# A change to a kernel

A Trainium2 kernel in Tile. Each change is traced through the code before it is run; then its result is given, and at the end why.

## The inputs

From the reference program:

~~~python
D_MODEL = 1024
BATCH = 1
SEQ = 256
DEPTH = 2
N_HEADS = 16
HEAD_DIM = D_MODEL // N_HEADS
D_FF = 4 * D_MODEL
N_A_LAYERS = DEPTH // 2
N_B_LAYERS = DEPTH - N_A_LAYERS
MOBA_BLOCK = 256
MOBA_TOPK = 3
MOBA_Q_CHUNK = 16
FOX_Q_BLOCK = 128
RMS_EPS = 1e-6
NEG_INF = -1e30
DEPTH_2 = 1
EXPAND = 2
D_MIX = EXPAND * D_MODEL
D_SSD = D_MIX // 2
D_MLA = D_MIX - D_SSD
SSD_HEAD_DIM = 64
SSD_HEADS = D_SSD // SSD_HEAD_DIM
SSD_GROUPS = 2
SSD_HPG = SSD_HEADS // SSD_GROUPS
SSD_STATE = 128
CONV_WIDTH = 4
CHUNK = 128
MLA_HEADS = 8
QK_NOPE = 64
QK_ROPE = 32
QK_DIM = QK_NOPE + QK_ROPE
V_HEAD = D_MLA // MLA_HEADS
Q_LORA = 384
KV_LORA = 256
ROPE_THETA = 10000.0
Q_BLOCK = 128
D_FF_2 = 2816
N_MOD = 9
EPS = 1e-6
D_CONV = D_SSD + 2 * SSD_GROUPS * SSD_STATE
IN_WIDTHS = (D_SSD, D_SSD, SSD_GROUPS * SSD_STATE, SSD_GROUPS * SSD_STATE,
             SSD_HEADS, Q_LORA, KV_LORA, QK_ROPE)
D_IN_PROJ = sum(IN_WIDTHS)
IN_SPLITS = tuple(int(v) for v in np.cumsum(IN_WIDTHS)[:-1])
def setup_inputs(seed=0):
    out = dict(first_inputs(seed))
    for name, value in second_inputs(seed + 1).items():
        if name != "x":
            out[name + "_2"] = value
    return out
def setup_inputs(seed=0):
    import zlib
    import numpy as np
    out = dict(_drawn_inputs(seed))
    spreads = {}
    factors = {'attn_norm': 8.0,
     'kv_norm': 8.0,
     'mlp_norm': 3.275,
     'final_norm': 2.708,
     'conv_b_2': 7.442,
     'd_skip_2': 7.442,
     'ssd_norm_w_2': 3.302,
     'q_norm_w_2': 8.0,
     'kv_norm_w_2': 3.142,
     'mla_norm_w_2': 3.257,
     'norm_ffn2_2': 3.438}
    for name, (base, spread) in spreads.items():
        noise = np.random.default_rng([zlib.crc32(name.encode()), seed]).standard_normal(out[name].shape)
        drawn = base * np.exp(spread * noise) if base else spread * noise
        out[name] = __import__('jax').numpy.asarray(drawn.astype(out[name].dtype))
    for name, factor in factors.items():
        out[name] = (out[name] * factor).astype(out[name].dtype)
    return out
~~~

## The kernel

This version passes the check below. Parts that the changes do not touch are left out, as marked.

~~~python
import math
from contextlib import ExitStack
import concourse.bass as bass
import concourse.tile as tile
from concourse import mybir
from concourse._compat import with_exitstack
from concourse.bass_isa import ReduceOp
F32 = mybir.dt.float32
F32R = mybir.dt.float32r
I32 = mybir.dt.int32
AF = mybir.ActivationFunctionType
OP = mybir.AluOpType
AX = mybir.AxisListType
S = 256
D = 1024
H = 16
NEG = -1e30
EPS = 1e-6
TP = 128
F2 = 2816
D_CONV = 1536
INV_FREQ = [10000.0 ** (-i / 16.0) for i in range(16)]
@with_exitstack
def kernel_body(ctx: ExitStack, tc: tile.TileContext, a: dict, out: bass.AP):
    nc = tc.nc
    PE, ACT, DVE, POOL = nc.tensor, nc.scalar, nc.vector, nc.gpsimd
    def pool(name, bufs, **kw):
        return ctx.enter_context(tc.tile_pool(name=name, bufs=bufs, **kw))
    WB, RB = 5, 5
    const = pool("const", 1)
    rawp = pool("rawp", RB)
    whp = pool("whp", WB)
    res = pool("res", 1)
    b4 = pool("b4", 6)
    s2 = pool("s2", 3)
    adap = pool("adap", 2)
    tiny = pool("tiny", 24)
    trp = pool("trp", 4)
    cbp = pool("cbp", 3)
    dram = pool("dram", 1, space=bass.MemoryType.DRAM)
    psa = pool("psa", 4, space=bass.MemoryType.PSUM)
    psm = pool("psm", 4, space=bass.MemoryType.PSUM)
    ctx.enter_context(tc.manual_schedule())
    def acc_ps(shape=(TP, 512)):
        return psa.tile(list(shape), F32, tag="acc", name="acc")
    def mm_ps(shape=(TP, 512)):
        return psm.tile(list(shape), F32, tag="mm", name="mm")
    BUFS = {"x": 4, "q": 12, "m": 10, "ra": 3, "rb": 6, "pr": 3, "pT": 4, "gm": 3, "rr": 1}
    def sb(tag, shape=(TP, 512), dt=F32, name=None):
        return s2.tile(list(shape), dt, tag=tag, name=name or tag, bufs=BUFS[tag])
    def big(shape=(TP, D), name="b"):
        return b4.tile(list(shape), F32, tag="b", name=name)
    def tt(shape, name="t", dt=F32):
        return tiny.tile(list(shape), dt, tag="t", name=name)
    def f(ap):
        return ap.bitcast(F32)
    def tok(t):
        return slice(t * TP, (t + 1) * TP)
    def cols(s):
        return slice(s * 512, (s + 1) * 512)
    sides = []
    def start(gen):
        s = [gen, 1]
        sides.append(s)
        return s
    def advance(s):
        try:
            s[1] = next(s[0]) or 1
        except StopIteration:
            sides.remove(s)
    def tick():
        for s in list(sides):
            s[1] -= 1
            if s[1] <= 0:
                advance(s)
    def finish(*some):
        while any(s in sides for s in some):
            for s in some:
                if s in sides:
                    advance(s)
    plan = []
    ready = {}
    at = {"dma": 0, "prep": 0, "live": 0}
    ada_order = [(None, j, half, kk) for j in range(9) for half in range(2) for kk in range(4)]
    mixed = {"rate": 0.0, "due": 0.0}
    def slab(w, r0, nk, c0, n, gain=None, m=None):
        m = m or max(1, 1024 // n)
        got = []
        for k in range(0, nk, m):
            j = min(m, nk - k)
            plan.append((w, r0 + k * TP, j, c0, n, None if gain is None else gain[k:k + j]))
            got.append(len(plan) - 1)
            mixed["due"] += mixed["rate"]
            if mixed["due"] >= 1 and ada_order:
                mixed["due"] -= 1
                plan.append(ada_order.pop(0))
        return got
    def load_ahead():
        while at["dma"] < min(len(plan), at["prep"] + RB):
            e = plan[at["dma"]]
            if e[0] is None:
                j, half, kk = e[1:]
                raw = rawp.tile([TP, 2, 512], F32, tag="raw", name="raw")
                src = a["w_ada_2"][0, kk * 256:(kk + 1) * 256, j * D + half * 512:j * D + half * 512 + 512]
            else:
                w, r, m, c0, n, _ = e
                raw = rawp.tile([TP, m, n], F32, tag="raw", name="raw")
                src = w[r:r + m * TP, c0:c0 + n]
            nc.sync.dma_start(raw, src.rearrange("(k p) f -> p k f", p=TP))
            ready[at["dma"]] = raw
            at["dma"] += 1
    def prepare():
        i = at["prep"]
        raw, e = ready.pop(i), plan[i]
        at["prep"] += 1
        if e[0] is None:
            ada_step(raw, *e[1:])
            return
        m, n, gain = e[2], e[4], e[5]
        hi = whp.tile([TP, m, n], F32R, tag="wh", name="wh")
        lo = whp.tile([TP, m, n], F32R, tag="wl", name="wl")
        if gain is None:
            ACT.copy(hi, raw)
            DVE.tensor_tensor(lo, raw, f(hi), op=OP.subtract)
        else:
            for k in range(m):
# ... lines 127 to 129 left out
        ready[i] = [(hi[:, k], lo[:, k]) for k in range(m)]
        at["live"] += 1
    def feed():
        load_ahead()
        while at["prep"] < len(plan) and at["live"] < WB:
            prepare()
            load_ahead()
    def take(i):
        feed()
        return ready[i]
    def done(i):
        ready.pop(i)
        at["live"] -= 1
    def by_t(xT, t):
        return [(x[0][:, j, tok(t)], x[1][:, j, tok(t)]) for x in xT for j in range(4)]
    def part(p, xs, ws, first, last):
        for n, ((xh, xl), (wh, wl)) in enumerate(zip(xs, ws)):
            PE.matmul(p, lhsT=xh, rhs=wh, start=first and n == 0, stop=False)
            PE.matmul(p, lhsT=xh, rhs=wl, start=False, stop=False)
            PE.matmul(p, lhsT=xl, rhs=wh, start=False, stop=last and n == len(ws) - 1)
    def by_token(idx, xs, ps, first=True, last=True, token_first=False, after=None, before=None):
        at_k = [sum(plan[i][2] for i in idx[:n]) for n in range(len(idx))]
        order = [(n, t) for t in range(2) for n in range(len(idx))] if token_first else \
            [(n, t) for n in range(len(idx)) for t in range(2)]
        for n, t in order:
            if before is not None:
                before(t, at_k[n])
            ws = take(idx[n])
            part(ps[t], xs(t)[at_k[n]:at_k[n] + len(ws)], ws, first and n == 0, last and n == len(idx) - 1)
            if t == 1:
                done(idx[n])
            if after is not None and n == len(idx) - 1:
                after(t)
            tick()
    def by_feature(idx, xT, ps, before=None):
        k = 0
        for i in idx:
            if before is not None:
                before(k)
            for wh, wl in take(i):
                xh, xl = (z[:, k % 4, :] for z in xT[k // 4])
                for n in range(2 * len(ps)):
                    c = slice(n * TP, (n + 1) * TP)
                    o = ps[n // 2][:, n % 2, :]
                    PE.matmul(o, lhsT=wh[:, c], rhs=xh, start=k == 0 and n % 2 == 0, stop=False)
                    PE.matmul(o, lhsT=wh[:, c], rhs=xl, start=False, stop=False)
                    PE.matmul(o, lhsT=wl[:, c], rhs=xh, start=False, stop=k == 7 and n % 2 == 1)
                k += 1
                if k % 2:
# ... lines 179 to 181 left out
    def pair(tag, shape=(TP, 512)):
        return sb(tag, shape, F32R, tag + "h"), sb(tag, shape, F32R, tag + "l")
    def split(hi, lo, src):
        ACT.copy(hi, src)
        DVE.tensor_tensor(lo, src, f(hi), op=OP.subtract)
    def transposed_into(hi, lo, blocks):
        p = mm_ps((TP, len(blocks), TP))
        for j, b in enumerate(blocks):
            PE.transpose(p[:, j, :], b, ident)
        split(hi, lo, p)
    def blocks(x, n=4):
        return [x[:, k * TP:(k + 1) * TP] for k in range(n)]
    def transposed(bl, tag):
        hi, lo = pair(tag, (TP, len(bl), TP))
        transposed_into(hi, lo, bl)
        return [(hi[:, j, :], lo[:, j, :]) for j in range(len(bl))]
    def new_xT():
        return [pair("x", (TP, 4, S)) for _ in range(2)]
    def into_xT(xT, t, s, bl):
        if not xT:
            xT += new_xT()
        hi, lo = xT[s]
        transposed_into(hi[:, :, tok(t)], lo[:, :, tok(t)], bl)
    def hidden_part(q):
        hi, lo = pair("m", (TP, 2, S))
        split(hi, lo, q)
        return [(hi[:, j, :], lo[:, j, :]) for j in range(2)]
    def by_block(hT):
        return lambda t: [(x[:, tok(t)], y[:, tok(t)]) for x, y in hT]
    def square_sum(ss, i, x, n):
        junk = sb("ra", name="junk")
        ACT.activation(out=junk[:, 0:x.shape[1]], in_=x, func=AF.Square, scale=n ** -0.5, accum_out=ss[:, i:i + 1])
    def mean_square(parts, n, eps=EPS):
        ss = tt((TP, 2), "ss")
        for i, x in enumerate(parts):
            square_sum(ss, i, x, n)
        return total(ss, len(parts), eps)
    def total(ss, n, eps):
        v = tt((TP, 1), "v")
        if n == 2:
            DVE.tensor_scalar(v, ss[:, 0:1], ss[:, 1:2], eps, op0=OP.add, op1=OP.add)
        else:
            DVE.tensor_scalar(v, ss[:, 0:1], eps, None, op0=OP.add)
        return v
    def rsqrt(v):
        y = tt((TP, 1), "y")
        POOL.tensor_tensor(y, v, minus_half, op=OP.pow)
        return y
    def halves(x):
        return [x[:, 0:512], x[:, 512:1024]]
    def row_bc(src, n, dst, queue=None):
        (queue or nc.gpsimd).dma_start(dst, src.unsqueeze(0).to_broadcast([TP, n]))
        return dst
    def log1p_of(e, shape):
# ... lines 236 to 244 left out
            DVE.scalar_tensor_tensor(out=r, in0=r, scalar=1.0 / c, in1=q, op0=OP.add, op1=OP.mult)
        DVE.scalar_tensor_tensor(out=r, in0=r, scalar=1.0, in1=z, op0=OP.add, op1=OP.mult)
        DVE.tensor_scalar(r, r, 2.0, None, op0=OP.mult)
        return r
    ident = const.tile([TP, TP], F32)
    POOL.memset(ident, 0.0)
    POOL.affine_select(out=ident, in_=ident, pattern=[[-1, TP]], compare_op=OP.not_equal,
                       fill=1.0, base=0, channel_multiplier=1)
    minus_half = const.tile([TP, 1], F32)
    POOL.memset(minus_half, -0.5)
    h = [res.tile([TP, D], F32, name=f"h{t}") for t in range(2)]
    def columns(n, parts, queue):
        rows = sb("ra", (TP, TP), name="rows")
        r = 0
        for src in parts:
            m = src.shape[0]
            queue.dma_start(rows[r:r + m, :], src)
            r += m
        c = const.tile([TP, n], F32, name=f"cols{n}")
        p = mm_ps((TP, n))
        PE.transpose(p, rows[0:n, :], ident[0:n, 0:n])
        DVE.tensor_copy(c, p)
        return c
    def col_list(c, i, n):
        return [c[:, i + k:i + k + 1] for k in range(n)]
    cols0 = columns(16, [a["attn_norm"].rearrange("l (k p) -> (l k) p", p=TP)], nc.scalar)
    for t in range(2):
        nc.sync.dma_start(h[t], a["x"][0, tok(t), :])
    g_attn = [col_list(cols0, 0, 8), col_list(cols0, 8, 8)]
    cols1 = const.tile([TP, 24], F32)
    cols2 = const.tile([TP, 89], F32)
    g_mlp = [col_list(cols1, 0, 8), col_list(cols1, 8, 8)]
    g_kv = col_list(cols1, 16, 8)
    def plan_attention(qkv, w_o):
        ids = {}
        for g in range(2):
            for n in ((2, 0, 1) if g == 0 else (0, 1, 2)):
                w, c0, gain = qkv[n]
                ids["qkv"[n], g] = slab(w, 0, 8, c0 + g * 512, 512, gain)
        for g in range(2):
            for s in range(2):
                ids["o", g, s] = slab(w_o, g * 512, 4, s * 512, 512)
        return ids
    def plan_hidden(ups, w_down, cuts, rate):
        up, down = [], []
        for j in range(len(cuts) + 1):
            mixed["rate"] = rate if 0 < j < len(cuts) - 1 else 0.0
            if j < len(cuts):
                c0, n = cuts[j]
                up.append([slab(w, 0, 8, c0, n, g, m=2 if n == 512 else 4) for w, g in ups])
            if j > 0:
                c0, n = cuts[j - 1]
                down.append([slab(w_down, c0, n // TP, s * 512, 512) for s in range(2)])
        mixed.update(rate=0.0, due=0.0)
        return up, down
    MLP_CUTS = [(j * 512, 512) for j in range(8)]
    FFN_CUTS = [(0, 512), (2560, 256)] + [(j * 512, 512) for j in range(1, 5)]
    wq = a["moba_w_qkv"][0]
    w_in, w_out = a["w_in_2"][0], a["w_out_2"][0]
    A0 = plan_attention([(wq, n * D, g_attn[0]) for n in range(3)], a["w_o"][0])
    M0 = plan_hidden([(a["w_up"][0], g_mlp[0])], a["w_down"][0], MLP_CUTS, 0.5)
    A1 = plan_attention([(a["fox_w_q"][0], 0, g_attn[1]), (a["w_kv"], 0, g_kv), (a["w_kv"], D, g_kv)], a["w_o"][1])
    M1 = plan_hidden([(a["w_up"][1], g_mlp[1])], a["w_down"][1], MLP_CUTS, 0.5)
    F1 = plan_hidden([(a["ffn1_w_gate_2"][0], None), (a["ffn1_w_up_2"][0], None)], a["ffn1_w_down_2"][0], FFN_CUTS,
                     0.75)
    X = {"dt": slab(w_in, 0, 8, 2560, 400), "ckv": slab(w_in, 0, 8, 2960, 288, m=2),
         "bc": slab(w_in, 0, 8, D + 1024, 512)}
    for hf in range(2):
        X["uq", hf] = slab(a["w_uq_2"][0], 0, 3, hf * 384, 384, col_list(cols2, 60, 3))
        for q in range(2):
            X["ukv", hf, q] = slab(a["w_ukv_2"][0], 0, 2, hf * 768 + q * 384, 384, col_list(cols2, 63, 2))
    for g in range(2):
        X["xs", g] = slab(w_in, 0, 8, D + g * 512, 512)
    for g in range(2):
        X["z", g] = slab(w_in, 0, 8, g * 512, 512)
    for n, (r0, c) in enumerate(((D, 73), (D + 512, 77), (0, 65), (512, 69))):
        for s in range(2):
            X["out", n, s] = slab(w_out, r0, 4, s * 512, 512, col_list(cols2, c, 4))
    F2 = plan_hidden([(a["ffn2_w_gate_2"][0], None), (a["ffn2_w_up_2"][0], None)], a["ffn2_w_down_2"][0], FFN_CUTS,
                     0.0)
    load_ahead()
    ones = const.tile([TP, TP], F32)
    POOL.memset(ones, 1.0)
    upper = const.tile([TP, TP], F32)
    POOL.affine_select(out=upper, in_=ones, pattern=[[1, TP]], compare_op=OP.is_ge,
                       fill=0.0, base=0, channel_multiplier=-1)
    after = const.tile([TP, TP], F32)
    POOL.affine_select(out=after, in_=ones, pattern=[[-1, TP]], compare_op=OP.is_gt,
                       fill=0.0, base=0, channel_multiplier=1)
    dist = const.tile([TP, S], F32)
    POOL.iota(dist, pattern=[[-1, S]], base=TP, channel_multiplier=1, allow_small_or_imprecise_dtypes=True)
    POOL.affine_select(out=dist, in_=dist, pattern=[[-1, S]], compare_op=OP.is_ge, fill=1e32,
                       base=TP, channel_multiplier=1)
    mask = const.tile([TP, S], F32)
    POOL.memset(mask, 0.0)
    POOL.affine_select(out=mask, in_=mask, pattern=[[-1, S]], compare_op=OP.is_ge, fill=NEG,
                       base=TP, channel_multiplier=1)
    ada = {}
    def ada_step(raw, j, half, kk):
        if kk == 0:
            if half == 0:
                ada[j] = dram.tile([1, D], F32, name=f"mod{j}")
            acc = adap.tile([TP, 512], F32, tag="ada", name="ada")
            POOL.memset(acc, 0.0)
            nc.gpsimd.dma_start(acc[0:1, :], a["b_ada_2"][:, j * D + half * 512:j * D + half * 512 + 512])
            ada["acc"] = acc
        acc = ada["acc"]
        for i in range(2):
            k = 2 * kk + i
            DVE.scalar_tensor_tensor(out=acc, in0=raw[:, i, :], scalar=c_act[:, k:k + 1], in1=acc,
                                     op0=OP.mult, op1=OP.add)
        if kk == 3:
            POOL.partition_all_reduce(acc, acc, TP, ReduceOp.add)
            row = acc[0:1, :]
            if j in (2, 8):
                POOL.tensor_scalar(row, row, 0.5, None, op0=OP.mult)
            nc.gpsimd.dma_start(ada[j][:, cols(half)], row)
    norm2 = [a["norm_ffn1_2"][0], a["norm_mix_2"][0], a["norm_ffn2_2"][0]]
    def modulation(j):
        m = big(name="mod")
        nc.gpsimd.dma_start(m, ada[j].to_broadcast([TP, D]))
        if j % 3 == 1:
            g = row_bc(norm2[j // 3], D, big(name="gn"))
            POOL.tensor_scalar(m, m, 1.0, None, op0=OP.add)
            POOL.tensor_tensor(m, m, g, op=OP.mult)
        return m
    def attention(halves_, scores, biased, values, put, ready_v=lambda: True, spacing=2):
        sc, ex, pT = {}, {}, {}
        waiting = []
        n = len(halves_)
        for s in range(n + 1):
            if waiting and ready_v():
                give(waiting.pop(0), halves_, pT, values, put)
            if s >= 1:
                t, nh = halves_[s - 1][:2]
                pr, sm = ex.pop(s - 1)
                p = mm_ps((TP, nh * (t + 1), TP))
                for i in range(nh):
                    for kb in range(t + 1):
                        PE.transpose(p[:, i * (t + 1) + kb, :], pr[:, i, kb * TP:(kb + 1) * TP], ident)
                o = sb("pT", (TP, nh * (t + 1), TP))
                ACT.copy(o, p)
# ... lines 387 to 390 left out
            if s < n:
# ... lines 392 to 394 left out
                pr = sb("pr", (TP, nh, (t + 1) * TP))
                scale = biased(s, pr, sc.pop(s))
                m = tt((TP, nh), "m")
                DVE.tensor_reduce(out=m, in_=pr, axis=AX.X, op=OP.max, negate=True)
# ... lines 399 to 405 left out
            yield spacing
        while waiting:
            if ready_v():
                give(waiting.pop(0), halves_, pT, values, put)
            yield 1
    def give(i, halves_, pT, values, put):
        t, nh = halves_[i][:2]
        o_T, rs = pT.pop(i)
        vs = values(i)
        n = vs[0][0].shape[1]
        o = mm_ps((TP, nh, n))
        for j in range(nh):
            for kb in range(t + 1):
                PE.matmul(o[:, j, :], lhsT=o_T[:, j * (t + 1) + kb, :], rhs=vs[j][kb], start=kb == 0, stop=kb == t)
        put(i, o, rs)
    HALVES = [(0, 4, 0, 0), (0, 4, 0, 1), (1, 2, 0, 0), (1, 2, 0, 1), (1, 2, 4, 0), (1, 2, 4, 1)]
    def heads_attention(g, q, k, v, bias, mixT):
        mix = [None, None]
        def head(i, j):
            return HALVES[i][2] + HALVES[i][3] + 2 * j
        def scores(i):
            t, nh, h0, half = HALVES[i]
            got = [mm_ps((TP, nh, (t + 1) * TP)) for _ in range(2)]
            for j in range(nh):
                blk, b = divmod(h0 // 2 + j, 2)
                for e in range(2):
                    r = slice(64 * e, 64 * e + 64)
                    PE.matmul(got[e][:, j, :], lhsT=q[blk][r, b, tok(t)], rhs=k[blk][r, b, 0:(t + 1) * TP],
                              start=True, stop=True)
            return {i: got[0], i + 1: got[1]}
# ... lines 436 to 448 left out
        def values(i):
            t, nh = HALVES[i][:2]
            return [[v[kb][:, head(i, j) * 64:(head(i, j) + 1) * 64] for kb in range(t + 1)] for j in range(nh)]
        def put(i, o, rs):
            t, nh, h0, e = HALVES[i]
            if mix[t] is None:
                mix[t] = sb("rb", (TP, 8, 64), name="mix")
            DVE.tensor_tensor(mix[t][:, h0 + e:h0 + 2 * nh:2, :], o, rs.unsqueeze(2).to_broadcast([TP, nh, 64]),
                              op=OP.mult)
        def run():
            yield from attention(HALVES, scores, biased, values, put, lambda: len(v) == 2, 3 if g == 0 else 2)
            for t in range(2):
                mixT[t] += transposed(blocks(mix[t].rearrange("p a b -> p (a b)")), "m")
                yield 1
        return run()
    def attention_layer(layer, ids, xT, vs, chains, next_chain):
        rstd, rrow = [], []
        def before(t, k):
            finish(chains[t][k // 4])
        def roots():
# ... lines 469 to 478 left out
            for t in range(2):
                PE.transpose(p[:, tok(t)], ys[t], ident)
            r = sb("rr", (TP, S), name="rrow")
            ACT.copy(r, p)
            rrow.append(r)
        def values(g, v):
            ps = [acc_ps() for _ in range(2)]
            rt = []
            def before0(t, k):
                if g == 0:
                    before(t, k)
                    if t == 1 and k == 4:
                        rt.append(start(roots()))
            def evacuate(t):
                if g == 0 and t == 0:
                    return
                for u in (range(2) if g == 0 else (t,)):
                    if g == 0 and u == 0:
                        finish(*rt)
                    o = sb("q", name="vtok")
                    ACT.mul(o, ps[u], rstd[u])
                    v.append(o)
            by_token(ids["v", g], lambda t: by_t(xT, t), ps, before=before0, after=evacuate)
        def queries(n, g):
            ps = [acc_ps((TP, 2, S)) for _ in range(2)]
            by_feature(ids[n, g], xT, ps)
            got = []
            for p in ps:
                o = sb("q", (TP, 2, S), name=n + "T")
                DVE.tensor_tensor(o, p, rrow[0].unsqueeze(1).to_broadcast([TP, 2, S]), op=OP.mult)
                got.append(o)
            return got
# ... lines 511 to 526 left out
        finish(chain0)
        acc = [[acc_ps() for _ in range(2)] for _ in range(2)]
        for s in range(2):
            by_token(ids["o", 0, s], lambda t: mixT[0][t], [acc[t][s] for t in range(2)], last=False)
        finish(chain1)
        def update(t, s):
            DVE.tensor_tensor(h[t][:, cols(s)], acc[t][s], h[t][:, cols(s)], op=OP.add)
            next_chain(t, s)
        token_first([ids["o", 1, s] for s in range(2)], lambda t: mixT[1][t], acc, False, update, True)
    def token_first(ids, xs, acc, first, update, by_half=False):
        for t, s in ((0, 0), (1, 0), (0, 1), (1, 1)) if by_half else ((0, 0), (0, 1), (1, 0), (1, 1)):
            n = 0
            for i in ids[s]:
                ws = take(i)
                part(acc[t][s], xs(t)[n:n + len(ws)], ws, first and n == 0, i == ids[s][-1])
                n += len(ws)
                if t == 1:
                    done(i)
                if i == ids[s][-1]:
                    update(t, s)
                tick()
    def raw_chain(xT, ss, vs):
        chains = [[None, None], [None, None]]
        def chain(t, s):
            if s == 0:
                ss[t] = tt((TP, 2), "ss")
            square_sum(ss[t], s, h[t][:, cols(s)], D)
            yield 1
            into_xT(xT, t, s, blocks(h[t][:, cols(s)]))
            if s == 1:
                vs[t].append(total(ss[t], 2, EPS))
        def go(t, s):
            chains[t][s] = start(chain(t, s))
        return chains, go
    def residual_chain():
        xT, vs = [], [[], []]
        chains, go = raw_chain(xT, [None, None], vs)
        return xT, vs, chains, go
    def hidden(plans, cuts, up, update, by_half=False):
        acc = [[None, None], [None, None]]
        made = None
        ups, downs = plans
        for j in range(len(cuts) + 1):
            new = up(j, ups[j]) if j < len(cuts) else None
            if j == 1:
                acc = [[acc_ps() for _ in range(2)] for _ in range(2)]
            if 0 < j < len(cuts):
                for s in range(2):
                    by_token(downs[j - 1][s], by_block(made), [acc[t][s] for t in range(2)], first=j == 1, last=False)
            elif j == len(cuts):
                token_first(downs[j - 1], by_block(made), acc, False, lambda t, s: update(t, s, acc[t][s]),
                            by_half)
            made = new
    def mlp(layer, plans, xT, vs, chains, next_chain, between=lambda j: None, by_half=True):
        r2 = [None, None]
# ... lines 582 to 584 left out
            def before(k):
                if j == 0:
                    finish(chains[0][k // 4], chains[1][k // 4])
# ... lines 588 to 600 left out
        def update(t, s, p):
            DVE.scalar_tensor_tensor(out=h[t][:, cols(s)], in0=p, scalar=r2[t], in1=h[t][:, cols(s)],
                                     op0=OP.mult, op1=OP.add)
            next_chain(t, s)
        hidden(plans, MLP_CUTS, up, update, by_half)
    def forget_bias(xT, rstd, bias):
# ... lines 607 to 617 left out
        for t in range(2):
            PE.transpose(p[:, t, :], fT[:, tok(t)], ident[0:H, 0:H])
        for t in range(2):
            DVE.scalar_tensor_tensor(out=y[:, t, :], in0=p[:, t, :], scalar=rstd[t], in1=bf_bc,
                                     op0=OP.mult, op1=OP.add)
        e = tt((TP, 2, H), "fe")
        DVE.scalar_tensor_tensor(out=e, in0=y, scalar=-1.0, in1=y, op0=OP.mult, op1=OP.min)
        ACT.activation(out=e, in_=e, func=AF.Exp)
        yield 1
        l1 = log1p_of(e, (TP, 2, H))
        lf = tt((TP, 2, H), "lf")
        DVE.scalar_tensor_tensor(out=lf, in0=y, scalar=0.0, in1=l1, op0=OP.min, op1=OP.subtract)
        yield 2
        p = mm_ps((TP, 2, H))
# ... lines 632 to 635 left out
        c = const.tile([TP, 2, H], F32, name="c")
# ... lines 637 to 639 left out
        for t in range(2):
            PE.transpose(p[:, tok(t)], c[:, t, :], ident)
        cT = sb("ra", (H, S), name="cT")
        ACT.mul(cT, p, -1.0)
        cd = dram.tile([H, S], F32, name="cd")
        nc.gpsimd.dma_start(cd, cT)
        x1s = []
        for r in range(0, H, 4):
            x1 = big((TP, 4, S), "fb1")
            nc.gpsimd.dma_start(x1, cd[r:r + 4, :].unsqueeze(0).to_broadcast([TP, 4, S]))
            x1s.append(x1)
        yield 4
        def build(g):
            x0 = big((TP, 8, TP), "fb0")
            bias[0].append(x0)
            bias[1].extend(x1s[2 * g:2 * g + 2])
            for q in range(2):
                x1 = x1s[2 * g + q]
                r = 8 * g + 4 * q
                for i in range(4):
                    DVE.scalar_tensor_tensor(out=x0[:, 4 * q + i, :], in0=x1[:, i, 0:TP],
                                             scalar=c[:, 0, r + i:r + i + 1], in1=mask[:, TP:S],
                                             op0=OP.add, op1=OP.add)
                    DVE.scalar_tensor_tensor(out=x1[:, i, :], in0=x1[:, i, :], scalar=c[:, 1, r + i:r + i + 1],
                                             in1=mask, op0=OP.add, op1=OP.add)
                    if i % 2:
                        yield 1
        yield from build(0)
        bias.append(start(build(1)))
    const_tiles = {n: const.tile([TP, H], F32, name=n) for n in ("bf_bc", "dtb_bc", "a_bc", "ds_bc")}
    bf_bc, dtb_bc, a_bc, ds_bc = const_tiles.values()
    c_act = const.tile([TP, 8], F32)
    sin = const.tile([TP, 2, 16], F32)
    cos = const.tile([TP, 2, 16], F32)
    wf = [const.tile([TP, 8, H], F32R, name=n) for n in ("wfh", "wfl")]
    def fill_columns(c, parts):
        rows = sb("rb", (TP, TP), name="rows")
        r = 0
        for src in parts:
            m = src.shape[0]
            nc.gpsimd.dma_start(rows[r:r + m, :], src)
            r += m
        yield 4
        p = mm_ps((TP, r))
        PE.transpose(p, rows[0:r, :], ident[0:r, 0:r])
        DVE.tensor_copy(c, p)
    def setup():
        by_row = [a["conv_w_2"][0].rearrange("w (k p) -> (w k) p", p=TP)] + \
            [a[n][0].rearrange("(k p) -> k p", p=TP)
             for n in ("conv_b_2", "q_norm_w_2", "kv_norm_w_2", "ssd_norm_w_2", "mla_norm_w_2", "c_2")]
        yield from fill_columns(cols1, [a["mlp_norm"].rearrange("l (k p) -> (l k) p", p=TP),
                                        a["kv_norm"].rearrange("(k p) -> k p", p=TP)])
        raw = sb("rb", (TP, 8, H), name="wf")
        nc.gpsimd.dma_start(raw, a["w_f"].rearrange("(k p) f -> p k f", p=TP))
        for n, t in (("b_f", bf_bc), ("dt_bias_2", dtb_bc), ("a_log_2", a_bc), ("d_skip_2", ds_bc)):
            row_bc(a[n] if n == "b_f" else a[n][0], H, t)
        pos_i = tt((TP, 2), "pos_i", I32)
        nc.gpsimd.dma_start(pos_i, a["positions_2"].rearrange("o (t p) -> p (o t)", p=TP))
        POOL.tensor_tensor(raw, raw, cols1[:, 16:24].unsqueeze(2).to_broadcast([TP, 8, H]), op=OP.mult)
        POOL.tensor_copy(wf[0], raw)
        POOL.tensor_tensor(wf[1], raw, f(wf[0]), op=OP.subtract)
        yield from fill_columns(cols2, by_row)
        POOL.tensor_scalar(cols2[:, 0:60], cols2[:, 0:60], 0.5, None, op0=OP.mult)
        pos = tt((TP, 2), "pos")
        POOL.tensor_copy(pos, pos_i)
        freq = tt((TP, 16), "freq")
        for i in range(16):
            POOL.memset(freq[:, i:i + 1], INV_FREQ[i])
        ang = tt((TP, 2, 16), "ang")
        turns = tt((TP, 2, 16), "turns")
        DVE.tensor_tensor(ang, pos.unsqueeze(2).to_broadcast([TP, 2, 16]),
                          freq.unsqueeze(1).to_broadcast([TP, 2, 16]), op=OP.mult)
        DVE.tensor_scalar(turns, ang, 1.0 / (2 * math.pi), 12582912.0, op0=OP.mult, op1=OP.add)
        DVE.tensor_scalar(turns, turns, 12582912.0, None, op0=OP.subtract)
        p1, p2 = 6.28125, 2029.0 / 2 ** 20
        for c in (p1, p2, 2 * math.pi - p1 - p2):
            DVE.scalar_tensor_tensor(out=ang, in0=turns, scalar=-c, in1=ang, op0=OP.mult, op1=OP.add)
        DVE.tensor_scalar(ang, ang, 3.1415925, -3.1415925, op0=OP.min, op1=OP.max)
        yield 1
        ACT.activation(out=c_act, in_=cols2[:, 81:89], func=AF.Silu)
        ACT.activation(out=sin, in_=ang, func=AF.Sin)
        DVE.scalar_tensor_tensor(out=ang, in0=ang, scalar=-1.0, in1=ang, op0=OP.mult, op1=OP.max)
        DVE.tensor_scalar(ang, ang, -1.0, math.pi / 2, op0=OP.mult, op1=OP.add)
        ACT.activation(out=cos, in_=ang, func=AF.Sin)
        ACT.activation(out=a_bc, in_=a_bc, func=AF.Exp)
    def modulated(xT, t, src, r, shift, gain):
        ys = []
        for s in range(2):
            y = sb("rb", name="hn")
            DVE.scalar_tensor_tensor(out=y, in0=src[s], scalar=r, in1=gain[:, cols(s)], op0=OP.mult, op1=OP.mult)
            ys.append(y)
        for s in range(2):
            DVE.tensor_tensor(ys[s], ys[s], shift[:, cols(s)], op=OP.add)
        yield 1
        for s in range(2):
            into_xT(xT, t, s, blocks(ys[s]))
    def add_gated(acc, t, s, gate):
        y = sb("ra", name="gated")
        DVE.tensor_tensor(y, acc, gate[:, cols(s)], op=OP.mult)
        DVE.tensor_tensor(h[t][:, cols(s)], h[t][:, cols(s)], y, op=OP.add)
    def norm_chain(shift, gain):
        xT, ss, chains = [], [None, None], [None, None]
        def rest(t):
            yield 1
            r = rsqrt(total(ss[t], 2, EPS))
            yield 1
            yield from modulated(xT, t, halves(h[t]), r, shift, gain)
        def go(t, s):
            if s == 0:
                ss[t] = tt((TP, 2), "ss")
            square_sum(ss[t], s, h[t][:, cols(s)], D)
            if s == 1:
                chains[t] = start(rest(t))
        return xT, chains, go
    def two_norms_chain(fin, shift, gain):
        xT, ss, su, u, chains = [], [None, None], [None, None], [[], []], [None, None]
        def rest(t):
            yield 1
            v, w = total(ss[t], 2, EPS), total(su[t], 2, 0.0)
            DVE.scalar_tensor_tensor(out=w, in0=v, scalar=EPS, in1=w, op0=OP.mult, op1=OP.add)
            rr, r = rsqrt(w), rsqrt(v)
            yield 1
            yield from modulated(xT, t, u[t], rr, shift, gain)
            for s in range(2):
                DVE.tensor_scalar(h[t][:, cols(s)], u[t][s], r, None, op0=OP.mult)
        def go(t, s):
            if s == 0:
                ss[t], su[t] = tt((TP, 2), "ss"), tt((TP, 2), "su")
            y = sb("rb", name="u")
            DVE.tensor_tensor(y, h[t][:, cols(s)], fin[:, cols(s)], op=OP.mult)
            square_sum(ss[t], s, h[t][:, cols(s)], D)
            square_sum(su[t], s, y, D)
            u[t].append(y)
            if s == 1:
                chains[t] = start(rest(t))
        return xT, chains, go
    def ffn(plans, xT, chains, gate, next_chain, between):
        pending = []
        def first_up(ids):
            parts = [pair("m", (TP, 2, S)) for _ in range(2)]
            sg = []
            def gates(t):
                x = sb("ra", name="sg")
                ACT.activation(out=x, in_=ps[t], func=AF.Silu)
                sg.append(x)
            def chain(t, q):
                yield 1
                for i, (hi, lo) in enumerate(parts):
                    transposed_into(hi[:, :, tok(t)], lo[:, :, tok(t)], blocks(q)[2 * i:2 * i + 2])
            def products(t):
                q = sb("rb", name="gu")
                DVE.tensor_tensor(q, sg[t], ps[t], op=OP.mult)
                pending.append(start(chain(t, q)))
# ... lines 793 to 819 left out
        def update(t, s, p):
            add_gated(p, t, s, gate() if callable(gate) else gate)
            next_chain(t, s)
        hidden(plans, FFN_CUTS, up, update)
    def rope(dst, src, t, n):
        c, s = (x[:, t, :].unsqueeze(1).to_broadcast([TP, n, 16]) for x in (cos, sin))
        u1, u2 = src[:, :, 0:16], src[:, :, 16:32]
        m = [trp.tile([TP, n, 16], F32, tag="tr", name="tr") for _ in range(4)]
        for o, u, w in ((m[0], u1, c), (m[1], u2, s), (m[2], u2, c), (m[3], u1, s)):
            DVE.tensor_tensor(o, u, w, op=OP.mult)
        DVE.tensor_tensor(dst[:, :, 0:16], m[0], m[1], op=OP.subtract)
        DVE.tensor_tensor(dst[:, :, 16:32], m[2], m[3], op=OP.add)
    def head_T(x, name):
        p = mm_ps((TP, 4, TP))
        for i in range(4):
            PE.transpose(p[0:96, i, :], x[:, i, :], ident)
        o = sb("q", (TP, 4, TP), name=name)
        ACT.copy(o[0:96], p[0:96])
        return o
    def mixer(xT, chains, gate, next_chain, between):
        kern = [col_list(cols2, w * 12, 12) for w in range(4)]
        kbias = col_list(cols2, 48, 12)
        dtr = keep.tile([TP, 2, H], F32, name="dtr")
        dt = keep.tile([TP, 2, H], F32, name="dt")
        dA = keep.tile([TP, 2, H], F32, name="dA")
        decay = keep.tile([TP, H], F32, name="decay")
        ea = keep.tile([TP, H], F32, name="ea")
        kr = [keep.tile([TP, 32], F32, name=f"kr{t}") for t in range(2)]
        cqT, ckT, rq, rk = [[], []], [[], []], [None, None], [None, None]
        latent = []
        def steps():
            e = tt((TP, 2, H), "dte")
            DVE.scalar_tensor_tensor(out=e, in0=dtr, scalar=-1.0, in1=dtr, op0=OP.mult, op1=OP.min)
            ACT.activation(out=e, in_=e, func=AF.Exp)
            yield 2
# ... lines 855 to 864 left out
        def latent_chain(x, n, dst, r, t, eps_n):
            ss = tt((TP, 2), "ss")
            square_sum(ss, 0, x[:, 0:eps_n], eps_n)
            yield 1
            r[t] = rsqrt(total(ss, 1, EPS))
            dst[t] += transposed(blocks(x, n), "m")
        def queries(t):
            DVE.tensor_tensor(dtr[:, t, :], ps1[t][:, 0:H], dtb_bc, op=OP.add)
            x = sb("rb", (TP, 384), name="cq")
            ACT.copy(x, ps1[t][:, H:400])
            latent.append(start(latent_chain(x, 3, cqT, rq, t, 384)))
            if t == 1:
                latent.append(start(steps()))
        def keys(t):
            x = sb("rb", (TP, 288), name="ckv")
            ACT.copy(x, ps2[t])
            latent.append(start(latent_chain(x, 2, ckT, rk, t, 256)))
            rope(kr[t].unsqueeze(1), x[:, 256:288].unsqueeze(1), t, 1)
# ... lines 883 to 905 left out
        def by_head(x):
            return x.rearrange("p (h d) -> p h d", d=64)
        def inputs(g, ps):
# ... lines 909 to 911 left out
            for t in range(2):
                p = mm_ps((TP, 4, TP))
                for c in range(4):
                    PE.transpose(p[:, c, :], xf[c // 2][:, c % 2, tok(t)], ident)
                x, y = sb("m", name="xs"), sb("m", name="xdt")
                ACT.copy(x, p.rearrange("p a b -> p (a b)"))
                for o, w in ((y, dt[:, t, 8 * g:8 * g + 8]), (x, ds_bc[:, 8 * g:8 * g + 8])):
                    POOL.tensor_tensor(by_head(o), by_head(x), w.unsqueeze(2).to_broadcast([TP, 8, 64]), op=OP.mult)
                xs_tok[t][g], xdt[t][g] = x, y
                yield 1
# ... lines 922 to 927 left out
        def query_heads(x, t):
            rope(x[:, :, 64:96], x[:, :, 64:96], t, 4)
            yield 1
            qT[t].append(head_T(x, "qT"))
        def key_heads(x, t):
            POOL.tensor_copy(x[:, :, 64:96], kr[t].unsqueeze(1).to_broadcast([TP, 4, 32]))
            yield 1
            kT[t].append(head_T(x, "kT"))
        for hf in range(2):
            ps = [mm_ps((TP, 4, 96)) for _ in range(2)]
            def q_out(t):
                x = sb("rb", (TP, 4, 96), name="qtok")
                ACT.mul(x, ps[t], rq[t])
                heads.append(start(query_heads(x, t)))
# ... lines 942 to 946 left out
                def kv_out(t):
                    ACT.mul(ktok[t][:, 2 * q:2 * q + 2, 0:64], ps[t][:, :, 0:64], rk[t])
                    ACT.mul(vt[t][:, 2 * q:2 * q + 2, :], ps[t][:, :, 64:192], rk[t])
                    if q == 1:
                        heads.append(start(key_heads(ktok[t], t)))
                        v[t].append(vt[t])
# ... lines 953 to 957 left out
        def scores(i):
            t, nh, g = halves_[i]
            p = mm_ps((TP, nh, (t + 1) * TP))
            for j in range(nh):
                hf, hd = divmod(g + j, 4)
                for kb in range(t + 1):
                    PE.matmul(p[:, j, tok(kb)], lhsT=qT[t][hf][0:96, hd, :], rhs=kT[kb][hf][0:96, hd, :],
                              start=True, stop=True)
            return {i: p}
        def biased(i, pr, sc):
            t, nh, g = halves_[i]
            mk = (mask[:, TP:S] if t == 0 else mask).unsqueeze(1).to_broadcast([TP, nh, (t + 1) * TP])
            DVE.tensor_tensor(pr, sc, mk, op=OP.add)
            return 1.0 / math.sqrt(96.0)
        def values(i):
            t, nh, g = halves_[i]
            return [[v[kb][(g + j) // 4][:, (g + j) % 4, :] for kb in range(t + 1)] for j in range(nh)]
        def put(i, o, rs):
            t, nh, g = halves_[i]
            DVE.tensor_tensor(ym[t][:, g * TP:(g + nh) * TP].rearrange("p (h d) -> p h d", d=TP), o,
                              rs.unsqueeze(2).to_broadcast([TP, nh, TP]), op=OP.mult)
        def latent_attention():
            yield from attention(halves_, scores, biased, values, put)
            ss = [tt((TP, 2), "ss") for _ in range(2)]
            for t in range(2):
                for s in range(2):
                    square_sum(ss[t], s, ym[t][:, cols(s)], D)
            yield 1
            r = [rsqrt(total(ss[t], 2, EPS)) for t in range(2)]
            yield 1
            for t in range(2):
                for s in range(2):
                    ACT.mul(ym[t][:, cols(s)], ym[t][:, cols(s)], r[t])
            yield 1
            for s in range(2):
                for t in range(2):
                    ymT[t] += transposed(blocks(ym[t][:, cols(s)]), "q")
                    yield 1
        ps = [acc_ps((TP, 2, S)) for _ in range(2)]
# ... lines 997 to 1003 left out
        def ssd(g):
            hs = slice(8 * g, 8 * g + 8)
            p = mm_ps((TP, TP))
            PE.transpose(p, bT[:, g, 0:TP], ident)
            bt = cbp.tile([TP, TP], F32, tag="cb", name="bt")
            ACT.copy(bt, p)
            xd = sb("rb", name="xdd")
            POOL.tensor_tensor(by_head(xd), by_head(xdt[0][g]), decay[:, hs].unsqueeze(2).to_broadcast([TP, 8, 64]),
                               op=OP.mult)
            cb = []
            for t in range(2):
                p = mm_ps((TP, TP))
                PE.matmul(p, lhsT=bT[:, g, tok(t)], rhs=cT[:, g, tok(t)], start=True, stop=True)
                x = cbp.tile([TP, TP], F32, tag="cb", name="cb")
                DVE.tensor_tensor(x, p, upper, op=OP.mult)
# ... lines 1019 to 1021 left out
            prev = None
            for s in range(len(units) + 2):
                if s < len(units):
                    t, b = units[s]
                    h0 = 8 * g + 4 * b
                    m = sb("gm", (TP, 4, TP))
                    POOL.tensor_tensor(m, after.unsqueeze(1).to_broadcast([TP, 4, TP]),
                                       dA[:, t, h0:h0 + 4].unsqueeze(2).to_broadcast([TP, 4, TP]), op=OP.mult)
                    ms[s] = m
                if s >= 2:
                    t, b = units[s - 2]
                    m, y = ms.pop(s - 2), xs_tok[t][g]
                    p = mm_ps((TP, 256))
                    for i in range(4):
# ... lines 1036 to 1038 left out
                    DVE.tensor_tensor(y[:, b * 256:(b + 1) * 256], y[:, b * 256:(b + 1) * 256], p, op=OP.add)
                if 1 <= s <= len(units):
                    t, b = units[s - 1]
                    m = ms[s - 1]
# ... lines 1043 to 1052 left out
                if s == 3:
                    p = mm_ps()
                    PE.matmul(p, lhsT=cT[:, g, tok(1)], rhs=prev, start=True, stop=True)
                    yo = sb("ra", (TP, 8, 64), name="yo")
                    DVE.tensor_tensor(yo, by_head(p), ea[:, hs].unsqueeze(2).to_broadcast([TP, 8, 64]), op=OP.mult)
# ... lines 1058 to 1077 left out
        def state_space(g, sz):
            yield from ssd(g)
            while len(sz) < 2:
                yield 1
            yield from gated(g, sz)
# ... lines 1083 to 1087 left out
        for g in range(2):
            psz = [acc_ps() for _ in range(2)]
            def z_out(t):
                th = sb("ra", name="th")
                ACT.activation(out=th, in_=psz[t], func=AF.Tanh, scale=0.5)
                y = sb("pT", name="sz")
                DVE.scalar_tensor_tensor(out=y, in0=th, scalar=1.0, in1=psz[t], op0=OP.add, op1=OP.mult)
                sz[g].append(y)
            by_token(X["z", g], xs, psz, after=z_out)
            if g == 0:
                finish(in1)
                between()
                ssd1 = start(state_space(1, sz[1]))
        acc = [[acc_ps() for _ in range(2)] for _ in range(2)]
        for n in range(3):
            if n == 2:
                finish(ssd0)
            src = ymT if n < 2 else yT
            for s in range(2):
                by_token(X["out", n, s], lambda t: src[t][4 * (n % 2):4 * (n % 2) + 4], [acc[t][s] for t in range(2)],
                         first=n == 0, last=False)
        finish(ssd1)
        def update(t, s):
            add_gated(acc[t][s], t, s, gate)
            next_chain(t, s)
        token_first([X["out", 3, s] for s in range(2)], lambda t: yT[t][4:8], acc, False, update)
    keep = const
    xT, vs, chains, go = residual_chain()
    for t in range(2):
# ... lines 1117 to 1127 left out
    def ahead1(j):
        if j == 3:
            mods.update((i, modulation(i)) for i in range(3))
            fin = row_bc(a["final_norm"], D, big(name="fin"))
            late["ffn1"] = two_norms_chain(fin, mods[0], mods[1])
    mlp(1, M1, cur[0], cur[1], cur[2], lambda t, s: late["ffn1"][2](t, s), ahead1, False)
    def ahead2(j):
        if j == 3:
            mods.update((i, modulation(i)) for i in range(3, 6))
            late["mix"] = norm_chain(mods[3], mods[4])
    ffn(F1, late["ffn1"][0], late["ffn1"][1], mods[2], lambda t, s: late["mix"][2](t, s), ahead2)
    def ahead3():
        mods.update((i, modulation(i)) for i in range(6, 8))
        late["ffn2"] = norm_chain(mods[6], mods[7])
    mixer(late["mix"][0], late["mix"][1], mods[5], lambda t, s: late["ffn2"][2](t, s), ahead3)
    def ahead4(j):
        if j == 1:
            mods[8] = modulation(8)
            late["fin"] = row_bc(a["norm_final_2"], D, big(name="fin"))
    ss = [None, None]
    def last(t):
        yield 1
        r = rsqrt(total(ss[t], 2, EPS))
        for s in range(2):
            y = sb("rb", name="y")
            DVE.scalar_tensor_tensor(out=y, in0=h[t][:, cols(s)], scalar=r, in1=late["fin"][:, cols(s)],
                                     op0=OP.mult, op1=OP.mult)
            nc.sync.dma_start(out[0, tok(t), cols(s)], y)
    def go_last(t, s):
        if s == 0:
            ss[t] = tt((TP, 2), "ss")
        square_sum(ss[t], s, h[t][:, cols(s)], D)
        if s == 1:
            start(last(t))
    ffn(F2, late["ffn2"][0], late["ffn2"][1], lambda: mods[8], go_last, ahead4)
    finish(*sides)
_INS = ['x', 'attn_norm', 'moba_w_qkv', 'fox_w_q', 'w_o', 'kv_norm', 'w_kv', 'w_f', 'b_f', 'mlp_norm',
        'w_up', 'w_down', 'final_norm', 'c_2', 'positions_2', 'w_ada_2', 'b_ada_2', 'norm_ffn1_2',
        'ffn1_w_gate_2', 'ffn1_w_up_2', 'ffn1_w_down_2', 'norm_mix_2', 'w_in_2', 'conv_w_2', 'conv_b_2',
        'dt_bias_2', 'a_log_2', 'd_skip_2', 'ssd_norm_w_2', 'q_norm_w_2', 'w_uq_2', 'kv_norm_w_2',
        'w_ukv_2', 'mla_norm_w_2', 'w_out_2', 'norm_ffn2_2', 'ffn2_w_gate_2', 'ffn2_w_up_2',
        'ffn2_w_down_2', 'norm_final_2']
_OUTS = [((1, 256, 1024), 'float32')]
def kernel(**inputs):
# ... lines 1172 to 1178 left out
    for name in _INS:
        a = _np.ascontiguousarray(inputs[name])
        arrays[f"in_{name}_dram"] = a
        args[name] = nc.dram_tensor(f"in_{name}_dram", a.shape, _mybir.dt.from_np(a.dtype), kind="ExternalInput").ap()
    outs = []
    for i, (shape, dtype) in enumerate(_OUTS):
        dt = _mybir.dt.from_np(_np.dtype(dtype))
        outs.append(nc.dram_tensor(f"out_{i}_dram", shape, dt, kind="ExternalOutput").ap())
# ... lines 1187 to 1192 left out
~~~

## The check

Each version is built for the chip and then run in the instruction-level simulator with its race detector on. The run must end, and the outputs must be finite and agree with the reference within bounds. A version can fail by a data race, a semaphore race, a deadlock, NaN or inf, wrong values, a read of memory that it has not written, or a refusal by the build. The simulator fills memory that was never written with NaN and refuses most reads of bytes that still belong to an earlier tile. Tile gives a tile its slot at its first write; tiles of one tag take their slots in the order in which the code first writes them, while other ready work may be reordered; a deadlock over slots is found when the kernel is built.

## Change 1, to the kernel above

~~~diff
--- before.py
+++ after.py
@@ -34,7 +34,7 @@
     b4 = pool("b4", 6)
     s2 = pool("s2", 3)
     adap = pool("adap", 2)
-    tiny = pool("tiny", 24)
+    tiny = pool("tiny", 18)
     trp = pool("trp", 4)
     cbp = pool("cbp", 3)
     dram = pool("dram", 1, space=bass.MemoryType.DRAM)
@@ -95,8 +95,8 @@
                 mixed["due"] -= 1
                 plan.append(ada_order.pop(0))
         return got
-    def load_ahead():
-        while at["dma"] < min(len(plan), at["prep"] + RB):
+    def load_ahead(most=RB):
+        while at["dma"] < min(len(plan), at["prep"] + most):
             e = plan[at["dma"]]
             if e[0] is None:
                 j, half, kk = e[1:]
@@ -269,7 +269,7 @@
         return [c[:, i + k:i + k + 1] for k in range(n)]
     cols0 = columns(16, [a["attn_norm"].rearrange("l (k p) -> (l k) p", p=TP)], nc.scalar)
     for t in range(2):
-        nc.sync.dma_start(h[t], a["x"][0, tok(t), :])
+        nc.sync.dma_start(h[t][:, cols(0)], a["x"][0, tok(t), cols(0)])
     g_attn = [col_list(cols0, 0, 8), col_list(cols0, 8, 8)]
     cols1 = const.tile([TP, 24], F32)
     cols2 = const.tile([TP, 89], F32)
@@ -322,6 +322,9 @@
             X["out", n, s] = slab(w_out, r0, 4, s * 512, 512, col_list(cols2, c, 4))
     F2 = plan_hidden([(a["ffn2_w_gate_2"][0], None), (a["ffn2_w_up_2"][0], None)], a["ffn2_w_down_2"][0], FFN_CUTS,
                      0.0)
+    load_ahead(2)
+    for t in range(2):
+        nc.sync.dma_start(h[t][:, cols(1)], a["x"][0, tok(t), cols(1)])
     load_ahead()
     ones = const.tile([TP, TP], F32)
     POOL.memset(ones, 1.0)
@@ -340,19 +343,25 @@
     POOL.affine_select(out=mask, in_=mask, pattern=[[-1, S]], compare_op=OP.is_ge, fill=NEG,
                        base=TP, channel_multiplier=1)
     ada = {}
+    def ada_begin(n):
+        acc = adap.tile([TP, 512], F32, tag="ada", name="ada")
+        for q in range(2):
+            i = 2 * n + q
+            POOL.tensor_scalar(acc[:, q * 256:(q + 1) * 256], b_ada, ident[:, i:i + 1], None, op0=OP.mult)
+        return acc
     def ada_step(raw, j, half, kk):
+        n = 2 * j + half
         if kk == 0:
             if half == 0:
                 ada[j] = dram.tile([1, D], F32, name=f"mod{j}")
-            acc = adap.tile([TP, 512], F32, tag="ada", name="ada")
-            POOL.memset(acc, 0.0)
-            nc.gpsimd.dma_start(acc[0:1, :], a["b_ada_2"][:, j * D + half * 512:j * D + half * 512 + 512])
-            ada["acc"] = acc
+            ada["acc"] = ada.pop("next", None) or ada_begin(n)
         acc = ada["acc"]
         for i in range(2):
             k = 2 * kk + i
             DVE.scalar_tensor_tensor(out=acc, in0=raw[:, i, :], scalar=c_act[:, k:k + 1], in1=acc,
                                      op0=OP.mult, op1=OP.add)
+        if kk == 2 and n < 17:
+            ada["next"] = ada_begin(n + 1)
         if kk == 3:
             POOL.partition_all_reduce(acc, acc, TP, ReduceOp.add)
             row = acc[0:1, :]
@@ -551,7 +560,7 @@
             if s == 0:
                 ss[t] = tt((TP, 2), "ss")
             square_sum(ss[t], s, h[t][:, cols(s)], D)
-            yield 1
+            yield 2
             into_xT(xT, t, s, blocks(h[t][:, cols(s)]))
             if s == 1:
                 vs[t].append(total(ss[t], 2, EPS))
@@ -669,6 +678,7 @@
     const_tiles = {n: const.tile([TP, H], F32, name=n) for n in ("bf_bc", "dtb_bc", "a_bc", "ds_bc")}
     bf_bc, dtb_bc, a_bc, ds_bc = const_tiles.values()
     c_act = const.tile([TP, 8], F32)
+    b_ada = const.tile([TP, 256], F32)
     sin = const.tile([TP, 2, 16], F32)
     cos = const.tile([TP, 2, 16], F32)
     wf = [const.tile([TP, 8, H], F32R, name=n) for n in ("wfh", "wfl")]
@@ -684,6 +694,9 @@
         PE.transpose(p, rows[0:r, :], ident[0:r, 0:r])
         DVE.tensor_copy(c, p)
     def setup():
+        yield 16
+        POOL.memset(b_ada, 0.0)
+        nc.gpsimd.dma_start(b_ada[0:36, :], a["b_ada_2"].rearrange("o (k p) -> (o k) p", p=256))
         by_row = [a["conv_w_2"][0].rearrange("w (k p) -> (w k) p", p=TP)] + \
             [a[n][0].rearrange("(k p) -> k p", p=TP)
              for n in ("conv_b_2", "q_norm_w_2", "kv_norm_w_2", "ssd_norm_w_2", "mla_norm_w_2", "c_2")]
~~~

### Trace

1. The hunks, in the diff's order.
 - `tiny`, tag "t": 24 slots become 18.
 - `load_ahead(most=RB)`: a parameter that bounds how far raw loads run ahead (tag "raw", 5 slots).
 - The first `h[t]` load covers `cols(0)` only.
 - After planning: `load_ahead(2)`, then `h[t][:, cols(1)]`, then the full `load_ahead()`.
 - `ada_begin(n)`: builds the [128, 512] bias accumulator (tag "ada", 2 slots) from `b_ada` and a column of `ident`. It is called at `kk == 2` for the next accumulator.
 - `raw_chain`: `yield 1` becomes `yield 2`.
 - `b_ada`: a new [128, 256] const tile.
 - `setup`: starts with `yield 16`, a memset of `b_ada`, and one DMA into rows 0 to 35.

2. Space. `b_ada` adds 1024 bytes per partition. The largest printed tiny tile is [128, 2, 16] = 128 bytes, so six fewer slots give back 768, and the net growth is 256 bytes. Sum of printed pools:
 - rawp 5×4096 = 20480; whp 2×5×4096 = 40960.
 - const about 8160: ident, ones, upper and after 2048; dist and mask 2048; b_ada 1024; wf 1024; cols 64+96+384; sin and cos 256; the four H tiles 256; c_act 32; minus_half padded to 32; c 128; the `keep` tiles 768.
 - res 8192; b4 24576.
 - s2: x 16384, q 24576, m 20480, ra 6144, rb 12288, pr 6144, pT 8192, gm 6144, rr 1024 = 101376.
 - adap 4096; tiny 2304; trp 1024; cbp 1536.

 The total is 212704. The Trainium skill gives about 208 KiB usable, about 212800 bytes, so about 100 remain. It is tight, and a const tile in unprinted lines could use the rest. The printed lines fit.

3. `h` loads. The two halves together cover columns 0 to 1023 of both tiles, with the same slice on source and destination. `cols` is still the function here; only `cols0` to `cols2` are other names. The printed readers are `square_sum(ss[t], s, h[t][:, cols(s)], D)` and `blocks(h[t][:, cols(s)])`, written after both loads. They depend on the half they read, and Tile supplies the waits. No byte of `h` lacks a writer.

4. `load_ahead(2)`: `at["prep"]` is 0, so entries 0 and 1 are loaded. The next `load_ahead()` loads entries 2 to 4, for five raw tiles in five slots. `RB` is assigned before the `def`, so the default resolves. Later calls use 5, as before. Each `ready[at["dma"]]` is still set in order; closed by `at["dma"] += 1`.

5. Bias arithmetic. `b_ada_2` holds 9×1024 = 9216 values, or 36 rows of 256. Step n = 2j + half covers flat offset 512n, which is rows 2n and 2n+1.
 - n = 0: rows 0 and 1.
 - n = 9 (j = 4, half = 1): rows 18 and 19, offset 4608 = 4·1024 + 512.
 - n = 17: rows 34 and 35, the last.

 `ident[:, i:i + 1]` keeps row i and zeroes the others, so each half of `acc` has one nonzero partition. `partition_all_reduce(acc, acc, TP, ReduceOp.add)` adds that row once. Earlier the bias sat on partition 0, and the column sum is the same. Rows 36 to 127 come from the memset, so zero multiplies finite data and no NaN enters. The operands are SBUF with a [128, 1] fp32 scalar on the Pool engine, with no PSUM involved.

6. Two "ada" slots. At n = 0, kk = 0, `ada_begin(0)` takes the first. At kk = 2, `ada_begin(1)` takes the second. At kk = 3 the first is reduced and stored by DMA. At n = 1, kk = 0, `pop("next")` gives the second. At its kk = 2, `ada_begin(2)` needs the first slot, whose last reader, `nc.gpsimd.dma_start(ada[j][:, cols(half)], row)`, was written two steps earlier. No instruction ahead in the order needs a later one. At n = 17 the guard `n < 17` makes no orphan tile. `ada_order` is consumed in order, so "next" always belongs to n + 1.

7. Is `b_ada` written before `ada_begin(0)`, and `cols1` before M0's gains, now that setup starts late? The line that starts `setup` is left out, so ticks are counted from the attention layer on the assumption that it starts before it. First tick: setup reaches `yield 16`. Tick 17: the memset, the `b_ada` DMA, and the first `rows`. Tick 21: `cols1` is copied. Tick 25: `cols2`. Tick 26: `c_act`.
 - Plan A0 has 24 qkv slabs (0 to 23) and 8 output slabs (24 to 31). M0's first slab is 32.
 - With `WB` = 5, slab 32 is prepared in `take(28)`, after the first output group.
 - `by_token` ticks before that: values 8 + 8 and outputs 8, which is 24 from printed `tick()` calls alone. `by_feature` ticks are in left-out lines and can only add.

 24 exceeds 21, so `cols1` is ready. The first ada entry comes after M0's first up slabs: 4 slabs at rate 0, then every second slab, around index 38. It is prepared no earlier than `take(34)`, after the remaining 8 output ticks, so at least 32 ticks against 26. `b_ada` at 17 and `c_act` at 26 both precede it.

8. Does the late setup collide over "rb"? `rows` is live from 17 to 21; `wf` is allocated and finished within the resume at 21; the second `rows` lives from 21 to 25. The attention layer runs beside it and takes two `mix` tiles per group. That is at most about four plus one or two, of six. `biased` is partly left out and cannot be counted.

9. Tiny slots. Can more than 18 be live? Slots come from a free pool, so only live tiles count.
 - Setup: `pos_i`, `pos`, `freq`, `ang`, `turns`, five at tick 25, most dead within that resume.
 - Attention: the row maximum, the sums, and the `rs` held in `pT`. The "pT" tag has four slots, so at most four `rs` wait; about six per attention and perhaps ten with two overlapping.
 - Layer: two `rstd`.

 About 17 at a pessimistic overlap, and likely fewer in practice, since each `give` frees an `rs`. In the mixer: `rq` and `rk` are four, plus `ss`, `v` and log1p temporaries. `log1p_of`, `forget_bias` and `steps` are partly left out, so no exact maximum can be formed. This one remains a small open risk.

10. `yield 2` in `raw_chain`. Readers are guarded by `finish(chains[t][k // 4])` and `finish(chains[0][k // 4], chains[1][k // 4])`, which run a chain to its end whatever its delay. `total(ss[t], 2, EPS)` follows both square sums: the s = 0 chain is started first and ticked first, and the s = 1 chain yields before `total`. `into_xT` creates `xT` at the first call in either order. "x" has four tiles per layer, and the old ones' matmuls are written before the update that starts the new chain.

11. `ada.pop("next", None) or ada_begin(n)` tests a tile's truth value. A plain object is true, and one whose length is 128 is true as well.

12. Weighing. No printed step leads to a failure. The riskiest new access is the read of `b_ada` in `ada_begin(0)`, closed by `POOL.memset(b_ada, 0.0)` at tick 17 against 32 or more ticks before the first ada step. What remains is the slot count of `tiny` (a build-time deadlock) and the roughly 100 spare bytes (a build refusal). The forecast is that the version passes.

Verdict before the run: it passes the check (chance of passing: 77 in 100).

### Result

The version passed the check.

## Why change 1 passed

A near version deadlocked:

~~~text
DeadlockException: Deadlock detected!
Tile raw_134 (needed by I-135, InstDMACopy from kernel.py::109) is waiting for a slot of tag 'raw' (without tag= or offset=, a tile's tag is its name) of pool 'rawp' (bufs=5); all of that tag's slots are held by raw_124, raw_126, raw_128, raw_130, raw_132.
If the tiles on a line above must be live at the same time, raise bufs= for their tag or give some of them another tag.
  line 1200, in kernel: with _tile.TileContext(nc) as tc:
~~~

From that version to this one:

~~~diff
--- before.py
+++ after.py
@@ -96,6 +96,6 @@
                 plan.append(ada_order.pop(0))
         return got
-    def load_ahead(n=RB):
-        while at["dma"] < min(len(plan), at["prep"] + n):
+    def load_ahead(most=RB):
+        while at["dma"] < min(len(plan), at["prep"] + most):
             e = plan[at["dma"]]
             if e[0] is None:
~~~

The easiest break was the bound on loads ahead in `load_ahead`. The `while` test is evaluated again after each load, and the body rebinds several locals, among them `n` in `w, r, m, c0, n, _ = e`. The parameter `most` is rebound nowhere, so `load_ahead(2)` issues entries 0 and 1, and the next call issues 2 to 4: five `raw` tiles for `RB = 5`.

The near version named that parameter `n`. The first weight entry has width 512, so after one load the test allowed `at["prep"] + 512` while `at["prep"]` was 0. The loop then asked for a sixth `raw` tile with no `prepare()` written before it. The message shows this: `raw_134` waits while five `raw` tiles hold all the slots. The readers that would free them are written only after the loop; that these readers close the cycle is likely, since the message names only the holders. No program was built, so nothing reached a chip.

The deciding rule is Python's: a parameter is a local that the tuple assignment overwrites. It comes from the code; the message confirms the slot limit. The older kernel compared against `RB`, which nothing rebinds.

The pass settles the build and the simulator only; no chip run is shown.

The trace in hindsight. The forecast was right. Step 4 came closest: it counted "five raw tiles in five slots" and said "Later calls use 5", but closed on `at["dma"] += 1` without checking that the loop body never rebinds `most`, which is what keeps the count true.

Step 6 is false at "written two steps earlier": the store is at n = 0, kk = 3 and `ada_begin(2)` at n = 1, kk = 2, three steps later. Step 3's list of printed readers is incomplete: the residual updates, such as `DVE.tensor_tensor(h[t][:, cols(s)], acc[t][s], h[t][:, cols(s)], op=OP.add)`, and `halves(h[t])` read `h` too, though also after both loads.

Steps 7, 8 and 9 rest on left-out lines; the "About 17" tiny tiles were an estimate. The pass settles that 18 tiny slots and the SBUF total suffice to build, and that the truth test of step 11 raises no error; it does not settle that a tile is true, since a false one would only make `ada_begin(n)` build the same values again.

To carry over. When a constant in a loop's test becomes a parameter, check every assignment in the loop body, tuple unpacking included, for that name, and count the loads that the test then allows against the slots of their tag.
